# A change to a kernel

A Trainium2 kernel in raw Bass. Each change is traced through the code before it is run; then its result is given, and at the end why.

## The inputs

From the reference program:

~~~python
D_MODEL = 1024
BATCH = 1
SEQ = 512
DEPTH = 2
DEC_BATCH = 1
DEC_SEQ = 64
PAST_LEN = 128
CHUNK = 64
N_META = 16
HEAD_DIM = 64
N_Q_HEADS = 16
N_KV_HEADS = 2
GROUP = N_Q_HEADS // N_KV_HEADS
ROT_DIM = HEAD_DIM // 4
ROPE_THETA = 500000.0
WINDOW = 128
WIN_CHUNKS = WINDOW // CHUNK
ATTN_SCALE = HEAD_DIM ** -0.5
SC_WIDTH = D_MODEL
SC_K = 3
CF_WIDTH = D_MODEL
CF_K = 31
D_FF = 2816
FFN_K = 3
NORM_EPS = 1e-5
NEG_BIG = -1e30
Q_W = N_Q_HEADS * HEAD_DIM
KV_W = N_KV_HEADS * HEAD_DIM
IN_SIZES = (Q_W, KV_W, KV_W, SC_WIDTH, SC_WIDTH, SC_WIDTH, CF_WIDTH, CF_WIDTH, 3 * D_MODEL)
N_IN = sum(IN_SIZES)
IN_SPLITS = tuple(int(c) for c in np.cumsum(IN_SIZES)[:-1])
kernel_name = 'hybrid_streaming_swa_shortconv_conformer_step'
_drawn_inputs = setup_inputs
def setup_inputs(seed: int = 0) -> dict:
    key = jax.random.key(seed)
    ks = jax.random.split(key, 32)
    f32 = jnp.float32
    nrm = lambda k, shape, s: jax.random.normal(k, shape, f32) * s
    swa_cache = min(WINDOW, PAST_LEN)
    return {
        'x_prompt': nrm(ks[0], (BATCH, SEQ, D_MODEL), 1.0),
        'x_sample': nrm(ks[1], (DEC_BATCH, DEC_SEQ, D_MODEL), 1.0),
        'cache_k': nrm(ks[2], (DEPTH, DEC_BATCH, swa_cache, N_KV_HEADS, HEAD_DIM), 1.0),
        'cache_v': nrm(ks[3], (DEPTH, DEC_BATCH, swa_cache, N_KV_HEADS, HEAD_DIM), 1.0),
        'state_sc': nrm(ks[4], (DEPTH, DEC_BATCH, SC_K - 1, SC_WIDTH), 0.5),
        'state_cf': nrm(ks[5], (DEPTH, DEC_BATCH, CF_K - 1, CF_WIDTH), 0.5),
        'state_ffn': nrm(ks[6], (DEPTH, DEC_BATCH, FFN_K - 1, 2 * D_FF), 1.0),
        'meta_tokens': nrm(ks[7], (N_META, D_MODEL), 1.0),
        'norm1_g': 1.0 + nrm(ks[8], (DEPTH, D_MODEL), 0.02),
        'w_in': nrm(ks[9], (DEPTH, D_MODEL, N_IN), D_MODEL ** -0.5),
        'b_gate': nrm(ks[10], (DEPTH, 3 * D_MODEL), 0.02),
        'attn_sinks': nrm(ks[11], (DEPTH, N_Q_HEADS), 0.5),
        'w_attn_out': nrm(ks[12], (DEPTH, Q_W, D_MODEL), Q_W ** -0.5),
        'sc_conv_w': nrm(ks[13], (DEPTH, SC_K, SC_WIDTH), SC_K ** -0.5),
        'w_sc_out': nrm(ks[14], (DEPTH, SC_WIDTH, D_MODEL), SC_WIDTH ** -0.5),
        'cf_conv_w': nrm(ks[15], (DEPTH, CF_K, CF_WIDTH), CF_K ** -0.5),
        'cf_ln_g': 1.0 + nrm(ks[16], (DEPTH, CF_WIDTH), 0.02),
        'cf_ln_b': nrm(ks[17], (DEPTH, CF_WIDTH), 0.02),
        'w_cf_out': nrm(ks[18], (DEPTH, CF_WIDTH, D_MODEL), CF_WIDTH ** -0.5),
        'w_o': nrm(ks[19], (DEPTH, D_MODEL, D_MODEL), D_MODEL ** -0.5),
        'norm2_g': 1.0 + nrm(ks[20], (DEPTH, D_MODEL), 0.02),
        'w_up': nrm(ks[21], (DEPTH, D_MODEL, 2 * D_FF), D_MODEL ** -0.5),
        'ffn_conv_w': nrm(ks[22], (DEPTH, FFN_K, 2 * D_FF), FFN_K ** -0.5),
        'w_down': nrm(ks[23], (DEPTH, D_FF, D_MODEL), D_FF ** -0.5),
        'final_g': 1.0 + nrm(ks[24], (D_MODEL,), 0.02),
    }
def setup_inputs(seed=0):
    import zlib
    import numpy as np
    out = dict(_drawn_inputs(seed))
    spreads = {}
    factors = {'b_gate': 8.0,
     'attn_sinks': 24.42,
     'cf_ln_g': 5.374,
     'cf_ln_b': 6.213,
     'final_g': 23.278,
     'state_sc': 2.985,
     'norm2_g': 2.751}
    for name, (base, spread) in spreads.items():
        noise = np.random.default_rng([zlib.crc32(name.encode()), seed]).standard_normal(out[name].shape)
        drawn = base * np.exp(spread * noise) if base else spread * noise
        out[name] = __import__('jax').numpy.asarray(drawn.astype(out[name].dtype))
    for name, factor in factors.items():
        out[name] = (out[name] * factor).astype(out[name].dtype)
    return out
~~~

## The kernel

This version passes the check below. Parts that the changes do not touch are left out, as marked.

~~~python
import numpy as np
import concourse.bass as bass
from concourse import mybir
from contextlib import ExitStack
F32 = mybir.dt.float32
F32R = mybir.dt.float32r
ALU = mybir.AluOpType
ACT = mybir.ActivationFunctionType
AX = mybir.AxisListType
DEPTH, D_MODEL, SEQ, N_META, DEC_SEQ, CHUNK, WINDOW, PAST = 2, 1024, 512, 16, 64, 64, 128, 128
HEAD_DIM, N_HEADS, N_KV, ROT, THETA = 64, 16, 2, 16, 500000.0
D_FF, SC_K, CF_K, FFN_K, EPS = 2816, 3, 31, 3, 1e-5
TP = N_META + SEQ
TOK = TP + DEC_SEQ
HALF = TOK // 2
KT = D_MODEL // 128
FT = D_FF // 128
THIRDS = (8, 8, 6)
SCALE = HEAD_DIM ** -0.5
N_CHUNK = 1 + SEQ // CHUNK
CF_H, S_H = CF_K - 1, SC_K - 1
CF_IN, CF_OUT = 2 * CF_H + TOK, CF_H + TOK
S_IN, S_OUT = 2 * S_H + TOK, S_H + TOK
VEC = {}
VEC_N = 0
# ... lines 26 to 29 left out
CON = {}
# ... lines 31 to 35 left out
P_CF, P_Q, P_K, P_V, P_OA, P_SC, P_OS, P_OC, P_WO, P_FF = 0, 16, 24, 25, 26, 42, 66, 82, 98, 106
PANELS = 174
A_N1, A_CF, A_Q, A_K, A_V, A_OA, A_SC, A_OS, A_MEAN, A_VAR, A_OC, A_N2, A_FF, NA = \
    0, 1, 9, 17, 18, 19, 27, 35, 37, 40, 45, 53, 54, 76
D_CF, D_Q, D_K, D_V, D_OA, D_SC, D_OS, D_OC, D_WO, D_FF, ND = 0, 8, 16, 20, 22, 30, 46, 54, 62, 70, 116
CHUNKS = N_CHUNK + 1
O_KD, O_VV, O_QS, O_P, O_PT1, O_PT2, O_ON = 0, 1440, 3488, 4512, 6048, 7072, 8096
O_QR, O_TQ, O_SG = 4512, 6048, 7232
O_SQ, O_RT, O_MU, O_NT = 0, 1244, 1866, 2488
O_CT, O_CH, O_CV, O_BT = 0, 1184, 2376, 3564
O_HG, O_HU, O_GC, O_UC, O_PB = 0, 1192, 2384, 3572, 4760
N_SCRATCH = 8608
# ... lines 48 to 52 left out
def a_free(l, a):
    return l * NA + a + 1
# ... lines 55 to 58 left out
def d_ready(l, d):
    return l * ND + d + 3
def chunk_span(c):
    if isinstance(c, int):
        if c == CHUNKS - 1:
            return TP, TP, WINDOW + DEC_SEQ
        if c == 0:
            return 0, 0, N_META
        if c < 3:
            return N_META + CHUNK * (c - 1), 0, N_META + CHUNK * c
    return c * CHUNK + (N_META - CHUNK), c * CHUNK + (N_META - 3 * CHUNK), 3 * CHUNK
def it2(l, n, v):
    return l * 16 + n * 2 + (v - 4)
def v_blocks(j):
# ... lines 73 to 78 stand in the diff
    return c - 2
def encoder(nc, weights, xt, vecs, consts, final_g, kcache, vcache, cfhist, spill, y, kp, vp, scp, cfp, ffp, ks, vs):
    ctx = ExitStack()
    def sb(name, shape, dt=F32):
        return ctx.enter_context(nc.sbuf_tensor(name, shape, dt))
    def sem(name):
        return ctx.enter_context(nc.semaphore(name))
    xh, xl = sb("xn_hi", [128, KT, TOK], F32R), sb("xn_lo", [128, KT, TOK], F32R)
    bh, bl = sb("branch_hi", [128, KT, TOK], F32R), sb("branch_lo", [128, KT, TOK], F32R)
    X = sb("x_q_merged", [128, KT, TOK])
    raw = sb("raw", [128, 2, KT * 128])
    wh, wl = sb("w_hi", [128, 2, KT * 128], F32R), sb("w_lo", [128, 2, KT * 128], F32R)
    scr = sb("scratch", [128, N_SCRATCH])
# ... lines 92 to 96 left out
    mx, nm, ds_, es = (sb(n, [128, N_KV, 4]) for n in ("score_max", "neg_max", "sink_diff", "sink_exp"))
    sums, rinv = sb("exp_sums", [128, N_KV, 4]), sb("inv_den", [128, N_KV, 4])
    nsink = sb("neg_sink", [128, DEPTH * 8])
    with nc.sbuf_tensor("glu", [128, KT, CF_IN], F32) as G, nc.sbuf_tensor("cf_acc", [128, KT, CF_OUT], F32) as acc:
        pass
    with nc.sbuf_tensor("merged_hi", [128, KT, TOK], F32R) as mh, nc.sbuf_tensor("merged_lo", [128, KT, TOK], F32R) as ml:
        pass
    PS = ctx.enter_context(nc.psum_tensor("ps", [128, 8, 512], F32))
    def view(off, n):
        return scr[:, off:off + n]
    def slot(off, n, s):
        return scr[:, off + n * s:off + n * (s + 1)]
    KD = view(O_KD, 2 * 720).rearrange("p (v n) -> p v n", v=2)
    VV = view(O_VV, 2048).rearrange("p (c j n) -> p c j n", c=8, j=2)
    ident, ones = con[:, CON["ident"]:CON["ident"] + 128], con[:, CON["ones"]:CON["ones"] + 128]
    cos, sin = con[:, CON["cos"]:CON["cos"] + TOK], con[:, CON["sin"]:CON["sin"] + TOK]
    eps = con[:, CON["eps"]:CON["eps"] + 1]
    def f(ap):
        return ap.bitcast(F32)
# ... lines 116 to 120 left out
    def tile(t, m, a=0, n=None):
        n = t.shape[2] if n is None else n
        if isinstance(m, int) and isinstance(a, int):
            return t[:, m, a:a + n]
        return t[:, :, :].rearrange("p t n -> p (t n)")[:, bass.ds(m * t.shape[2] + a, n)]
    def a_tile(a, n=HALF):
        b = 2 * (a % 2)
        return PS[:, b:b + 2, 0:n]
    def d_tile(d, n=HALF):
        b = 4 + 2 * (d % 2)
        return PS[:, b:b + 2, 0:n]
# ... lines 132 to 138 left out
    a_out, d_out = sem("a_out"), sem("d_out")
# ... lines 140 to 149 left out
    sq_done, sq_used = sem("sq_done"), sem("sq_used")
# ... lines 151 to 159 left out
    qs_done = sem("qs_done")
    s_done = sem("s_done")
    nm_done = sem("nm_done")
    mx_done = sem("mx_done")
    es_done, p_done = sem("es_done"), sem("p_done")
    t_done = sem("t_done")
    pt1_done, pt2_done = sem("pt1_done"), sem("pt2_done")
    den_done, rinv_done = sem("den_done"), sem("rinv_done")
    o_done, on_done, ot_done = sem("o_done"), sem("on_done"), sem("ot_done")
    oh_done, ol_done = sem("oh_done"), sem("ol_done")
    tap_done = sem("tap_done")
    mg_done = sem("mg_done")
    mg_hi, mg_lo = sem("mg_hi"), sem("mg_lo")
# ... lines 173 to 176 left out
    ln_sub, ln_mul, ln_silu = sem("ln_sub"), sem("ln_mul"), sem("ln_silu")
# ... lines 178 to 182 left out
    ff_hi, ff_lo = sem("ff_hi"), sem("ff_lo")
    ff_tail_done = sem("ff_tail_done")
    yn_done = sem("yn_done")
    nsink_done = sem("nsink_done")
    carrier = sem("carrier")
    thirds, at = [], (0, P_FF, A_FF, D_FF)
# ... lines 189 to 195 stand in the diff
        sp.dma_start(X[:, :, :], xt).then_inc(inputs_in, 16)
        sp.dma_start(vec[:, :], vecs).then_inc(inputs_in, 16)
        sp.dma_start(con[:, :], consts).then_inc(inputs_in, 16)
        sp.dma_start(fg[:, :], final_g).then_inc(inputs_in, 16)
        for s in range(2):
            sp.dma_start(raw[:, s, :], weights[s, :, :]).then_inc(raw_in[s], 16)
        with sp.Fori(0, DEPTH * PANELS // 2) as i:
# ... lines 203 to 207 left out
    def _(pool):
# ... lines 209 to 288 left out
        pool.wait_ge(kv_out, DEPTH * 7 * 16)
        pool.wait_ge(tails_out, DEPTH * 32)
    @block.tensor
    def _(pe):
        def panel(w, s, out, nk, rh, rl, kwait=None):
            pe.wait_ge(lo_done, w + 1)
            for k in range(nk):
                if kwait:
                    pe.wait_ge(kwait[0], kwait[1] + k + 1)
                wk = slice(k * 128, k * 128 + 128)
                for j, (a, b) in enumerate(((wh, rh), (wh, rl), (wl, rh))):
                    for h in range(2):
# ... lines 301 to 377 stand in the diff
                         (xh, xl), (xh, xl), kwait=(nx_lo, l * 16) if j == 0 else None)
            with pe.Fori(0, 4) as i:
                for j in range(2):
                    pe.wait_ge(a_out, l * NA + i * 2 + (A_Q + j + 1))
                    panel(W + i * 2 + (P_Q + j), j, a_tile(A_Q + j), KT, xh, xl)
                for j in range(2):
                    pe.wait_ge(a_out, l * NA + i * 2 + (A_Q + j + 3))
                    pe.wait_ge(d_out, l * ND + i * 2 + (D_Q + j + 1))
                    for h in range(2):
                        last = nc.tensor.matmul(d_tile(D_Q + j)[:, h, :], con[:, CON["rot"]:CON["rot"] + 128],
# ... lines 388 to 394 left out
            for j, name in enumerate(("ka", "kar", "kb", "kbr")):
                pe.wait_ge(d_out, d_free(l, D_K + j))
                for h in range(2):
                    last = nc.tensor.matmul(d_tile(D_K + j)[:, h, :], con[:, CON[name]:CON[name] + 128],
                                            slot(O_QR, TOK, 0)[:, h * HALF:(h + 1) * HALF], start=True, stop=True)
                last.then_inc(krot_ps, 1)
            pe.wait_ge(a_out, a_ready(l, A_V))
            for j in range(2):
                pe.wait_ge(d_out, d_free(l, D_V + j))
                nc.tensor.sem_inc(carrier, 1)
                for b, (t0, n) in enumerate(v_blocks(j)):
                    last = nc.tensor.transpose(PS[0:n, 4 + 2 * ((D_V + j) % 2) + b // 4, 128 * (b % 4):128 * (b % 4) + 128],
                                               slot(O_QR, TOK, 1)[:, t0:t0 + n], ident)
                last.then_inc(vt_ps, 1)
            pe.wait_ge(a_out, a_ready(l, A_V))
# ... lines 410 to 420 stand in the diff
                for j in range(2):
                    pair(l, W + i * 4 + (P_OA + 2 * j), (i * 2 + (A_OA + j), A_OA + j), (i * 2 + (D_OA + j), D_OA + j),
                         (xh, xl), (bh, bl))
            with pe.Fori(0, 4) as i:
                for j in range(2):
                    w = W + i * 6 + (P_SC + 3 * j)
                    pe.wait_ge(a_out, l * NA + i * 2 + (A_SC + j + 1))
                    panel(w, j % 2, a_tile(A_SC + j), KT, xh, xl)
                    for e in range(2):
                        pe.wait_ge(d_out, l * ND + i * 4 + (D_SC + 2 * j + e + 1))
                        panel(w + (1 + e), (j + 1 + e) % 2, d_tile(D_SC + 2 * j + e), KT, xh, xl)
            def out_sc(i0, n, a0):
                def body(i):
                    for j in range(2):
                        pair(l, W + i * 4 + (P_OS + 4 * i0 + 2 * j), (i * 2 + (a0 + j), a0 + j),
                             (i * 2 + (D_OS + 2 * i0 + j), D_OS + j), (xh, xl), (bh, bl),
                             kwait=None)
                if n == 1:
                    body(0)
                else:
                    with pe.Fori(0, n) as i:
                        body(i)
            pe.wait_ge(sc_lo, l * KT + KT)
            out_sc(0, 1, A_OS)
            pe.wait_ge(a_out, a_free(l, A_MEAN))
            pe.wait_ge(tap_done, l * 248 + 248)
            for m in range(KT):
                for h in range(2):
                    last = nc.tensor.matmul(a_tile(A_MEAN, 311)[:, h, :], ones, acc[:, m, h * 311:(h + 1) * 311],
# ... lines 450 to 456 stand in the diff
                    pe.wait_ge(a_out, l * NA + i * 2 + (A_OC + j + 1))
                    panel(W + i * 4 + (P_OC + 2 * j), 0, a_tile(A_OC + j), KT, xh, xl)
# ... lines 459 to 498 stand in the diff
                nc.scalar.activation(xh[:, m, :], slot(O_NT, TOK, m % 3), ACT.Identity, bias=0.0, scale=col(l, g, m)) \
                    .then_inc(nx_hi, 1)
        def gate(a, j, b, used):
            act.wait_ge(d_out, used)
            nc.scalar.activation(halves(slot(O_SG, TOK, j)), a_tile(a), ACT.Sigmoid, bias=b).then_inc(a_out, 1)
        nc.scalar.sem_inc(a_out, 2)
        nc.scalar.sem_inc(p_done, 2)
        nc.scalar.sem_inc(pt1_done, 1)
        act.wait_ge(raw_in[0], 16)
        nc.scalar.activation(wh[:, 0, :], raw[:, 0, :], ACT.Copy).then_inc(hi_done, 1)
# ... lines 509 to 517 stand in the diff
                    step(W + i * 4, P_CF + 2 * j, 0)
                    gate(A_CF + j, j, 0.0, l * ND + i * 2 + (D_CF + j + 1))
                    step(W + i * 4, P_CF + 2 * j + 1, 1)
            with act.Fori(0, 4) as i:
                for j in range(2):
                    step(W + i * 2, P_Q + j, j)
                    act.wait_ge(d_out, l * ND + i * 2 + (D_Q + j + 1))
                    nc.scalar.activation(halves(slot(O_QR, TOK, j)), a_tile(A_Q + j), ACT.Copy).then_inc(a_out, 1)
            step(W, P_K, 0)
            act.wait_ge(qrot, l * KT + KT)
# ... lines 528 to 564 stand in the diff
                    gate(A_OA + j, j, col(l, "bg", i * 2 + j), l * ND + i * 2 + (D_OA + j + 1))
                    step(W + i * 4, P_OA + 2 * j + 1, 1)
            act.wait_ge(kv_out, l * 112 + 112)
            with act.Fori(0, 4) as i:
                for j in range(2):
                    step(W + i * 6, P_SC + 3 * j, j)
                    act.wait_ge(d_out, l * ND + i * 4 + (D_SC + 2 * j))
                    nc.scalar.activation(halves(slot(O_CT, TOK, j)), a_tile(A_SC + j), ACT.Copy).then_inc(a_out, 1)
                    step(W + i * 6, P_SC + 3 * j + 1, 1 - j)
                    step(W + i * 6, P_SC + 3 * j + 2, j)
                    act.wait_ge(d_out, l * ND + i * 4 + (D_SC + 2 * j + 1 + 3))
                    nc.scalar.activation(tile(bh, i * 2 + j), slot(O_BT, TOK, j), ACT.Copy).then_inc(sc_hi, 1)
            def out_sc(i0, n, a0):
                def body(i):
                    for j in range(2):
                        step(W + i * 4, P_OS + 4 * i0 + 2 * j, 0)
                        gate(a0 + j, j, col(l, "bg", i * 2 + (KT + 2 * i0 + j)), l * ND + i * 2 + (D_OS + 2 * i0 + j + 1))
                        step(W + i * 4, P_OS + 4 * i0 + 2 * j + 1, 1)
                if n == 1:
                    body(0)
                else:
                    with act.Fori(0, n) as i:
                        body(i)
            out_sc(0, 1, A_OS)
            act.wait_ge(mean_ps, l + 1)
# ... lines 590 to 596 stand in the diff
                act.wait_ge(ln_mul, l * KT + m + 1)
                nc.scalar.activation(acc[:, m, :], acc[:, m, :], ACT.Silu, bias=col(l, "lnb", m), scale=col(l, "lng", m)) \
                    .then_inc(ln_silu, 1)
            for m in range(KT):
                act.wait_ge(ln_silu, l * KT + m + 1)
                nc.scalar.activation(bh[:, m, 0:TP], acc[:, m, 0:TP], ACT.Copy)
                nc.scalar.activation(bh[:, m, TP:TOK], acc[:, m, TP + CF_H:CF_OUT], ACT.Copy).then_inc(cf_hi, 1)
            with act.Fori(0, 4) as i:
                for j in range(2):
                    step(W + i * 4, P_OC + 2 * j, 0)
                    gate(A_OC + j, j, col(l, "bg", i * 2 + (2 * KT + j)), l * ND + i * 2 + (D_OC + j + 1))
                    step(W + i * 4, P_OC + 2 * j + 1, 1)
# ... lines 609 to 618 stand in the diff
                    for j in range(2):
                        m = i * 2 + (t0 + j)
                        step(W + i * 4, p0 + 2 * j, 0)
                        act.wait_ge(ff_tap, l * (FT * 6) + i * 12 + (t0 * 6 + 6 * j + 6))
                        act.wait_ge(ff_tail_done, l * (2 * FT) + i * 4 + (2 * t0 + 2 * j))
                        for piece in PIECES:
                            o = after(piece[3], S_H)
                            last = nc.scalar.activation(slot(O_HG, S_IN, j)[:, o:o + piece[2]], a_piece(a0 + j, piece), ACT.Copy)
                        last.then_inc(a_out, 1)
                        step(W + i * 4, p0 + 2 * j + 1, 1)
                        act.wait_ge(ff_tap, l * (FT * 6) + i * 12 + (t0 * 6 + 6 * j + 3 + 12))
                        nc.scalar.activation(slot(O_GC, S_OUT, j), slot(O_GC, S_OUT, j), ACT.Silu).then_inc(ff_silu, 1)
                        act.wait_ge(ff_prod, l * FT + i * 2 + (t0 + j + 1))
                        src = slot(O_PB, S_OUT, j)
# ... lines 633 to 643 stand in the diff
        V = nc.vector
        def low(s):
            return V.tensor_tensor(wl[:, s, :], raw[:, s, :], f(wh[:, s, :]), ALU.subtract).then_inc(lo_done, 1)
        def step(wbase, off, s):
            dve.wait_ge(panel_done, wbase + (off + 1))
            dve.wait_ge(hi_done, wbase + (off + 3))
            low(s)
        def rsqrt(a_at, n, count):
            dve.wait_ge(a_out, a_at)
            V.reciprocal(view(O_RT, 2 * n), view(O_RT, 2 * n)).then_inc(rs_done, 1)
            dve.wait_ge(rs_done, count)
        def norm(l, a, nxb, g, count):
# ... lines 656 to 667 left out
        def taps(l, k, t0, t1):
            for t in range(t0, t1):
                src = tile(G, t, k, CF_OUT)
                if isinstance(k, int) and k == 0:
                    V.tensor_scalar(acc[:, t, :], src, col(l, "cfw", t * CF_K), None, ALU.mult).then_inc(tap_done, 1)
                else:
                    dve.wait_ge(tap_done, l * 248 + k * 8 + (t - 7))
                    V.scalar_tensor_tensor(acc[:, t, :], src, col(l, "cfw", k + t * CF_K), acc[:, t, :], ALU.mult, ALU.add) \
                        .then_inc(tap_done, 1)
# ... lines 677 to 699 left out
        with dve.Fori(0, DEPTH) as l:
# ... lines 701 to 732 left out
            for v in range(N_KV):
# ... lines 734 to 737 left out
                dve.wait_ge(d_out, d_ready(l, D_K + 2 * v + 1))
                V.tensor_tensor(KD[:, v, 0:TP], slot(O_TQ, TOK, 0)[:, 0:TP], slot(O_TQ, TOK, 1)[:, 0:TP], ALU.add)
                V.tensor_tensor(KD[:, v, TP + WINDOW:720], slot(O_TQ, TOK, 0)[:, TP:TOK], slot(O_TQ, TOK, 1)[:, TP:TOK],
                                ALU.add).then_inc(krot, 1)
                dve.wait_ge(krot, l * 2 + v + 1)
            for j in range(2):
                dve.wait_ge(vt_ps, l * 2 + j + 1)
                b0 = 4 + 2 * ((D_V + j) % 2)
                groups = (((0, 0, 4, 128, 0), (1, 0, 3, 128, 4)), ((0, 0, 4, 64, 1), (1, 0, 3, 64, 5), (1, 3, 1, 16, 0)))[j]
                for b, c0, n, rows, v0 in groups:
                    last = V.tensor_copy(VV[0:rows, v0:v0 + n, j, :],
# ... lines 749 to 802 stand in the diff
                    taps(l, i * 2 + (15 + j), 0, 4)
                    step(W + i * 4, P_OA + 2 * j + 1, 1)
                    dve.wait_ge(a_out, l * NA + i * 2 + (A_OA + j + 3))
                    V.tensor_tensor(halves(tile(X, i * 2 + j)), halves(slot(O_SG, TOK, j)), d_tile(D_OA + j),
                                    ALU.mult).then_inc(d_out, 1)
                    taps(l, i * 2 + (15 + j), 4, 8)
            dve.wait_ge(kv_out, l * 112 + 112)
            for j in range(2):
                V.memset(slot(O_CH, S_IN, j)[:, 0:S_H], 0.0).then_inc(sc_hist, 1)
            with dve.Fori(0, 4) as i:
                for j in range(2):
# ... lines 814 to 820 left out
                    for piece in PIECES:
                        o = after(piece[3], S_H)
                        last = V.tensor_tensor(ch[:, o:o + piece[2]], slot(O_CT, TOK, j)[:, piece[3]:piece[3] + piece[2]],
# ... lines 824 to 831 left out
                    for piece in PIECES:
                        o = piece[3] + (S_H if piece[3] >= TP else 0)
                        last = V.tensor_tensor(bt[:, piece[3]:piece[3] + piece[2]], cv[:, o:o + piece[2]],
# ... lines 835 to 845 left out
                def body(i):
                    for j in range(2):
                        step(W + i * 4, P_OS + 4 * i0 + 2 * j, 0)
                        step(W + i * 4, P_OS + 4 * i0 + 2 * j + 1, 1)
                        dve.wait_ge(a_out, l * NA + i * 2 + (a0 + j + 3))
                        merge(i * 2 + (2 * i0 + j), j, D_OS + j, l * ND + i * 2 + (D_OS + 2 * i0 + j + 3))
# ... lines 852 to 933 left out
    at = np.cumsum([0, q, kv, kv] + [D_MODEL] * 8)
# ... lines 935 to 959 left out
        t0 = 0
# ... lines 961 to 1046 left out
~~~

## The check

Each version is built for the chip and then run in the instruction-level simulator with its race detector on. The run must end, and the outputs must be finite and agree with the reference within bounds. A version can fail by a data race, a semaphore race, a deadlock, NaN or inf, wrong values, a read of memory that it has not written, or a refusal by the build. The simulator fills memory that was never written with NaN and refuses most reads of bytes that still belong to an earlier tile. The race detector takes semaphore waits and drains, with what follows from them, as order. Queue order serves between TensorE's matmuls and transposes, except in the row-tile case below; on another engine it does not order a compute instruction's write after an earlier compute instruction's read, whatever the distance. It also counts as data races, when nothing orders them, two engines on one PSUM bank and 32-partition quadrant, reads included; two matmuls from different row tiles of one tiling mode into one bank and quadrant; and two Pool instructions in which different Q7 cores both read or both write the same 16 partitions, the cores being counted from each operand's start partition. A wait on an engine's compute instruction covers its earlier compute instructions. Most reads of SBUF or PSUM bytes last written under another tensor's name are refused, padding included.

## Change 1, to the kernel above

~~~diff
--- before.py
+++ after.py
@@ -73,6 +73,8 @@
     if j == 0:
         return [(0, 128)] + [(chunk_span(c)[1], 128) for c in range(3, N_CHUNK)]
     return [(chunk_span(c)[1] + 128, CHUNK) for c in range(3, N_CHUNK)] + [(TP, DEC_SEQ), (128, N_META)]
+def has(c):
+    return not isinstance(c, int) or 0 <= c < CHUNKS
 def v_tile(c):
     if isinstance(c, int):
         return 7 if c == CHUNKS - 1 else max(c - 2, 0)
@@ -189,7 +191,6 @@
     for n in THIRDS:
         thirds.append((at[0], n, at[1], at[2], at[3]))
         at = (at[0] + n, at[1] + 2 * n + KT, at[2] + n, at[3] + n + KT)
-    FF_PER, SC_TAPS = FT, KT
     block = ctx.enter_context(nc.Block())
     @block.sync
     def _(sp):
@@ -301,77 +302,110 @@
                         last = nc.tensor.matmul(out[:, h, :], a[:, s, wk], b[:, k, h * HALF:(h + 1) * HALF],
                                                 start=(k == 0 and j == 0), stop=(k == nk - 1 and j == 2))
             last.then_inc(panel_done, 1)
-        def sum_squares(l, a, base, n, t):
-            pe.wait_ge(a_out, a_free(l, a))
-            for m in range(KT):
-                pe.wait_ge(sq_done, base + m + 1)
-                for h in range(2):
-                    last = nc.tensor.matmul(a_tile(a, n)[:, h, :], ones, slot(O_SQ, 622, m % 2)[:, h * n:(h + 1) * n],
-                                            start=(m == 0), stop=(m == KT - 1))
-                last.then_inc(sq_used, 1)
+        def sum_squares(l, a, base, n, m, s):
+            first, final = isinstance(m, int) and m == 0, isinstance(m, int) and m == KT - 1
+            if first:
+                pe.wait_ge(a_out, a_free(l, a))
+            pe.wait_ge(sq_done, base + m + 1)
+            for h in range(2):
+                last = nc.tensor.matmul(a_tile(a, n)[:, h, :], ones, slot(O_SQ, 622, s)[:, h * n:(h + 1) * n],
+                                        start=first, stop=final)
+            last.then_inc(sq_used, 1)
+        def residual(l, w, d, nk, rh, rl, kwait, norm):
+            def body(i):
+                for j in range(2):
+                    pe.wait_ge(d_out, l * ND + i * 2 + (d + j + 1))
+                    panel(l * PANELS + i * 2 + (w + j), j, d_tile(d + j), nk, rh, rl, kwait=kwait if j == 0 else None)
+                    if norm is not None and (j or not isinstance(i, int)):
+                        sum_squares(*norm, HALF, i * 2 + (j - 1), 1 - j)
+            body(0)
+            with pe.Fori(1, 4) as i:
+                body(i)
+            if norm is not None:
+                sum_squares(*norm, HALF, KT - 1, 1)
         def pair(l, w, a, d, rg, ro, kwait=None):
             pe.wait_ge(a_out, a_free(l, a[0]))
             panel(w, 0, a_tile(a[1]), KT, *rg, kwait=kwait)
             pe.wait_ge(d_out, d_free(l, d[0]))
             panel(w + 1, 1, d_tile(d[1]), KT, *ro)
-        def attention(l, c, n):
-            q0, k0, nk = chunk_span(c)
+        def scores(l, c, n, v):
+            k0, nk = chunk_span(c)[1:]
+            it = l * 20 + n * 2 + v
+            pe.wait_ge(qs_done, it + 1)
+            pe.wait_ge(p_done, it + 1)
+            for i in range(4):
+                keys = KD[:, v, k0:k0 + nk] if isinstance(k0, int) else \
+                    view(O_KD, 1440)[:, bass.ds(k0 + 720 * v, nk)]
+                last = nc.tensor.matmul(PS[:, 2 * v + i // 2, 256 * (i % 2):256 * (i % 2) + nk],
+                                        view(O_QS + 512 * v + 128 * i, 128), keys, start=True, stop=True)
+            last.then_inc(s_done, 1)
+        def turn(l, c, n, v):
+            nk = chunk_span(c)[2]
+            n1, n2 = min(nk, 128), max(nk - 128, 0)
+            it = l * 20 + n * 2 + v
+            pe.wait_ge(p_done, it + 3)
+            pe.wait_ge(pt1_done, it + 1)
+            if n2:
+                pe.wait_ge(pt2_done, it2(l, n, v) + 1)
+            for i in range(4):
+                P = view(O_P + 768 * v + 192 * i, 192)
+                last = nc.tensor.transpose(PS[0:n1, 4, 128 * i:128 * i + 128], P[:, 0:n1], ident)
+                if n2:
+                    last = nc.tensor.transpose(PS[0:n2, 5, 128 * i:128 * i + 128], P[:, 128:nk], ident)
+            last.then_inc(t_done, 1)
+        def values(l, c, n, v):
+            nk = chunk_span(c)[2]
             n1, n2 = min(nk, 128), max(nk - 128, 0)
             vt = v_tile(c)
-            for v in range(N_KV):
-                it = l * 20 + n * 2 + v
-                pe.wait_ge(qs_done, it + 1)
-                pe.wait_ge(p_done, it + 1)
-                for i in range(4):
-                    keys = KD[:, v, k0:k0 + nk] if isinstance(k0, int) else \
-                        view(O_KD, 1440)[:, bass.ds(k0 + 720 * v, nk)]
-                    last = nc.tensor.matmul(PS[:, 2 * v + i // 2, 256 * (i % 2):256 * (i % 2) + nk],
-                                            view(O_QS + 512 * v + 128 * i, 128), keys, start=True, stop=True)
-                last.then_inc(s_done, 1)
-            for v in range(N_KV):
-                it = l * 20 + n * 2 + v
-                pe.wait_ge(p_done, it + 3)
-                pe.wait_ge(pt1_done, it + 1)
-                if n2:
-                    pe.wait_ge(pt2_done, it2(l, n, v) + 1)
-                for i in range(4):
-                    P = view(O_P + 768 * v + 192 * i, 192)
-                    last = nc.tensor.transpose(PS[0:n1, 4, 128 * i:128 * i + 128], P[:, 0:n1], ident)
-                    if n2:
-                        last = nc.tensor.transpose(PS[0:n2, 5, 128 * i:128 * i + 128], P[:, 128:nk], ident)
-                last.then_inc(t_done, 1)
-                pe.wait_ge(pt1_done, it + 2)
-                if n2:
-                    pe.wait_ge(pt2_done, it2(l, n, v) + 2)
-                pe.wait_ge(on_done, it + 1)
-                for i in range(4):
-                    for j, (nn, o) in enumerate(((n1, O_PT1), (n2, O_PT2))):
-                        if nn:
-                            if isinstance(vt, int):
-                                vals = VV[0:nn, vt, j, 64 * v:64 * v + 64]
-                            else:
-                                vals = scr[0:nn, bass.ds(vt * 256 + (O_VV + 128 * j + 64 * v), 64)]
-                            last = nc.tensor.matmul(PS[:, 6, 64 * i:64 * i + 64],
-                                                    scr[0:nn, o + 512 * v + 128 * i:o + 512 * v + 128 * i + 128], vals,
-                                                    start=(i == 0 and j == 0), stop=(j == (1 if n2 else 0)),
-                                                    skip_group_check=True)
-                last.then_inc(o_done, 1)
-            for v in range(N_KV):
-                it = l * 20 + n * 2 + v
-                pe.wait_ge(on_done, it + 2)
-                pe.wait_ge(ol_done, it + 1)
-                for j in range(2):
-                    last = nc.tensor.transpose(PS[:, 7, 128 * j:128 * j + 128],
-                                               view(O_ON + 256 * v + 128 * j, 128), ident)
-                last.then_inc(ot_done, 1)
+            it = l * 20 + n * 2 + v
+            pe.wait_ge(pt1_done, it + 2)
+            if n2:
+                pe.wait_ge(pt2_done, it2(l, n, v) + 2)
+            pe.wait_ge(on_done, it + 1)
+            for i in range(4):
+                for j, (nn, o) in enumerate(((n1, O_PT1), (n2, O_PT2))):
+                    if nn:
+                        if isinstance(vt, int):
+                            vals = VV[0:nn, vt, j, 64 * v:64 * v + 64]
+                        else:
+                            vals = scr[0:nn, bass.ds(vt * 256 + (O_VV + 128 * j + 64 * v), 64)]
+                        last = nc.tensor.matmul(PS[:, 6, 64 * i:64 * i + 64],
+                                                scr[0:nn, o + 512 * v + 128 * i:o + 512 * v + 128 * i + 128], vals,
+                                                start=(i == 0 and j == 0), stop=(j == (1 if n2 else 0)),
+                                                skip_group_check=True)
+            last.then_inc(o_done, 1)
+        def turn_back(l, n, v):
+            it = l * 20 + n * 2 + v
+            pe.wait_ge(on_done, it + 2)
+            pe.wait_ge(ol_done, it + 1)
+            for j in range(2):
+                last = nc.tensor.transpose(PS[:, 7, 128 * j:128 * j + 128], view(O_ON + 256 * v + 128 * j, 128), ident)
+            last.then_inc(ot_done, 1)
+        def attention(l, n):
+            if has(n):
+                scores(l, n, n, 0)
+            if has(n - 2):
+                values(l, n - 2, n - 2, 1)
+            if has(n - 1):
+                turn(l, n - 1, n - 1, 0)
+            if has(n - 2):
+                turn_back(l, n - 2, 0)
+            if has(n):
+                scores(l, n, n, 1)
+            if has(n - 1):
+                values(l, n - 1, n - 1, 0)
+                turn(l, n - 1, n - 1, 1)
+            if has(n - 2):
+                turn_back(l, n - 2, 1)
         nc.tensor.sem_inc(sq_used, 2)
         nc.tensor.sem_inc(s_done, 2)
         nc.tensor.sem_inc(t_done, 2)
         nc.tensor.sem_inc(o_done, 2)
         pe.wait_ge(inputs_in, 64)
+        for m in range(KT):
+            sum_squares(0, A_N1, 0, HALF, m, m % 2)
         with pe.Fori(0, DEPTH) as l:
             W = l * PANELS
-            sum_squares(l, A_N1, l * 24, HALF, X)
             with pe.Fori(0, 4) as i:
                 for j in range(2):
                     pair(l, W + i * 4 + (P_CF + 2 * j), (i * 2 + (A_CF + j), A_CF + j), (i * 2 + (D_CF + j), D_CF + j),
@@ -410,11 +444,12 @@
             pe.wait_ge(d_out, d_ready(l, D_V + 1))
             pe.wait_ge(cache_in, l * 32 + 32)
             pe.wait_ge(krot, l * 2 + 2)
-            for c in range(3):
-                attention(l, c, c)
-            with pe.Fori(3, N_CHUNK) as c:
-                attention(l, c, c)
-            attention(l, CHUNKS - 1, CHUNKS - 1)
+            for n in range(5):
+                attention(l, n)
+            with pe.Fori(5, N_CHUNK) as n:
+                attention(l, n)
+            for n in range(N_CHUNK, CHUNKS + 2):
+                attention(l, n)
             pe.wait_ge(ol_done, l * 20 + 21)
             nc.tensor.sem_inc(carrier, 1)
             with pe.Fori(0, 4) as i:
@@ -450,7 +485,8 @@
                                             start=(m == 0), stop=(m == KT - 1))
             last.then_inc(mean_ps, 1)
             out_sc(1, 1, A_MEAN + 1)
-            sum_squares(l, A_VAR, l * 24 + 8, 311, acc)
+            for m in range(KT):
+                sum_squares(l, A_VAR, l * 24 + 8, 311, m, m % 2)
             out_sc(2, 2, A_VAR + 1)
             with pe.Fori(0, 4) as i:
                 for j in range(2):
@@ -459,40 +495,37 @@
                     pe.wait_ge(d_out, l * ND + i * 2 + (D_OC + j + 1))
                     panel(W + i * 4 + (P_OC + 2 * j + 1), 1, d_tile(D_OC + j), KT, bh, bl,
                           kwait=(cf_lo, l * KT) if j == 0 else None)
-            with pe.Fori(0, 4) as i:
-                for j in range(2):
-                    pe.wait_ge(d_out, l * ND + i * 2 + (D_WO + j + 1))
-                    panel(W + i * 2 + (P_WO + j), j, d_tile(D_WO + j), KT, mh, ml,
-                          kwait=(mg_lo, l * KT) if j == 0 else None)
-            sum_squares(l, A_N2, l * 24 + 16, HALF, X)
+            residual(l, P_WO, D_WO, KT, mh, ml, (mg_lo, l * KT), (l, A_N2, l * 24 + 16))
             for t0, n, p0, a0, d0 in thirds:
                 with pe.Fori(0, n // 2) as i:
                     for j in range(2):
                         pair(l, W + i * 4 + (p0 + 2 * j), (i * 2 + (a0 + j), a0 + j), (i * 2 + (d0 + j), d0 + j),
                              (xh, xl), (xh, xl), kwait=(nx_lo, l * 16 + 8) if j == 0 else None)
-                with pe.Fori(0, 4) as i:
-                    for j in range(2):
-                        pe.wait_ge(d_out, l * ND + i * 2 + (d0 + n + j + 1))
-                        panel(W + i * 2 + (p0 + 2 * n + j), j, d_tile(d0 + n + j), n, bh, bl,
-                              kwait=(ff_lo, l * FT + t0) if j == 0 else None)
-        sum_squares(DEPTH, A_N1, DEPTH * 24, HALF, X)
+                residual(l, p0 + 2 * n, d0 + n, n, bh, bl, (ff_lo, l * FT + t0),
+                         (l + 1, A_N1, (l + 1) * 24) if t0 + n == FT else None)
     @block.scalar
     def _(act):
         def step(wbase, off, s):
             act.wait_ge(panel_done, wbase + (off + 1))
             act.wait_ge(raw_in[s], wbase * 8 + ((off - s) // 2 + 2) * 16)
             nc.scalar.activation(wh[:, s, :], raw[:, s, :], ACT.Copy).then_inc(hi_done, 1)
-        def squares(base, src, n, waits):
-            for m in range(KT):
-                waits(m)
-                act.wait_ge(sq_used, base + m + 1)
-                nc.scalar.activation(slot(O_SQ, 622, m % 2)[:, 0:n], src(m), ACT.Square).then_inc(sq_done, 1)
+        def square(base, m, s, src, n):
+            act.wait_ge(sq_used, base + m + 1)
+            nc.scalar.activation(slot(O_SQ, 622, s)[:, 0:n], src, ACT.Square).then_inc(sq_done, 1)
+        def residual(l, w, d, norm):
+            def body(i):
+                for j in range(2):
+                    step(l * PANELS + i * 2, w + j, j)
+                    if norm is not None:
+                        act.wait_ge(d_out, l * ND + i * 2 + (d + j + 3))
+                        square(norm, i * 2 + j, j, tile(X, i * 2 + j), TOK)
+            with act.Fori(0, 4) as i:
+                body(i)
         def root(l, a, base, n):
             act.wait_ge(sq_used, base + KT + 2)
             nc.scalar.activation(halves(view(O_RT, 2 * n)), a_tile(a, n), ACT.Sqrt, bias=eps, scale=1.0 / D_MODEL) \
                 .then_inc(a_out, 1)
         def norm(l, a, sqb, nxb, g):
-            squares(sqb, lambda m: X[:, m, :], TOK, lambda m: None)
             root(l, a, sqb, HALF)
             for m in range(KT):
                 act.wait_ge(nx_mul, nxb + m + 1)
@@ -509,9 +542,10 @@
         act.wait_ge(raw_in[1], 16)
         nc.scalar.activation(wh[:, 1, :], raw[:, 1, :], ACT.Copy).then_inc(hi_done, 1)
         act.wait_ge(inputs_in, 64)
+        for m in range(KT):
+            square(0, m, m % 2, X[:, m, :], TOK)
         with act.Fori(0, DEPTH) as l:
             W = l * PANELS
-            act.wait_ge(d_out, l * ND + 2)
             norm(l, A_N1, l * 24, l * 16, "g1")
             with act.Fori(0, 4) as i:
                 for j in range(2):
@@ -528,37 +562,47 @@
             nc.scalar.activation(halves(slot(O_QR, TOK, 0)), a_tile(A_K), ACT.Copy).then_inc(a_out, 1)
             step(W, P_V, 1)
             nc.scalar.activation(halves(slot(O_QR, TOK, 1)), a_tile(A_V), ACT.Copy).then_inc(a_out, 1)
-            def attention(c, n):
-                q0, k0, nk = chunk_span(c)
-                n1 = min(nk, 128)
+            def exps(n, v):
+                nk = chunk_span(n)[2]
+                it = l * 20 + n * 2 + v
+                act.wait_ge(nm_done, 2 * it + 2)
+                act.wait_ge(rinv_done, it + 1)
+                nc.scalar.activation(es[:, v, :], ds_[:, v, :], ACT.Exp).then_inc(es_done, 1)
+                act.wait_ge(t_done, it + 1)
+                for i in range(4):
+                    last = nc.scalar.activation(view(O_P + 768 * v + 192 * i, nk),
+                                                PS[:, 2 * v + i // 2, 256 * (i % 2):256 * (i % 2) + nk], ACT.Exp,
+                                                bias=nm[:, v, i:i + 1], scale=SCALE, accum_out=sums[:, v, i:i + 1])
+                last.then_inc(p_done, 1)
+            def copy_first(n, v):
+                n1 = min(chunk_span(n)[2], 128)
+                it = l * 20 + n * 2 + v
+                act.wait_ge(t_done, it + 3)
+                act.wait_ge(o_done, it + 1)
+                nc.scalar.activation(scr[0:n1, O_PT1 + 512 * v:O_PT1 + 512 * v + 512], PS[0:n1, 4, :], ACT.Copy) \
+                    .then_inc(pt1_done, 1)
+            def outputs_hi(n, v):
+                q0 = chunk_span(n)[0]
+                act.wait_ge(ot_done, l * 20 + n * 2 + v + 1)
+                src = PS[:, 7, 0:256].rearrange("p (t n) -> p t n", n=64)
+                dst = bh[:, 4 * v:4 * v + 4, q0:q0 + 64] if isinstance(q0, int) else bh[:, 4 * v:4 * v + 4, bass.ds(q0, 64)]
+                nc.scalar.activation(dst, src, ACT.Copy).then_inc(oh_done, 1)
+            def attention(n):
                 for v in range(N_KV):
-                    it = l * 20 + n * 2 + v
-                    act.wait_ge(nm_done, 2 * it + 2)
-                    act.wait_ge(rinv_done, it + 1)
-                    nc.scalar.activation(es[:, v, :], ds_[:, v, :], ACT.Exp).then_inc(es_done, 1)
-                    act.wait_ge(t_done, it + 1)
-                    for i in range(4):
-                        last = nc.scalar.activation(view(O_P + 768 * v + 192 * i, nk),
-                                                    PS[:, 2 * v + i // 2, 256 * (i % 2):256 * (i % 2) + nk], ACT.Exp,
-                                                    bias=nm[:, v, i:i + 1], scale=SCALE, accum_out=sums[:, v, i:i + 1])
-                    last.then_inc(p_done, 1)
-                for v in range(N_KV):
-                    it = l * 20 + n * 2 + v
-                    act.wait_ge(t_done, it + 3)
-                    act.wait_ge(o_done, it + 1)
-                    nc.scalar.activation(scr[0:n1, O_PT1 + 512 * v:O_PT1 + 512 * v + 512], PS[0:n1, 4, :], ACT.Copy) \
-                        .then_inc(pt1_done, 1)
-                for v in range(N_KV):
-                    it = l * 20 + n * 2 + v
-                    act.wait_ge(ot_done, it + 1)
-                    src = PS[:, 7, 0:256].rearrange("p (t n) -> p t n", n=64)
-                    dst = bh[:, 4 * v:4 * v + 4, q0:q0 + 64] if isinstance(q0, int) else bh[:, 4 * v:4 * v + 4, bass.ds(q0, 64)]
-                    nc.scalar.activation(dst, src, ACT.Copy).then_inc(oh_done, 1)
-            for c in range(3):
-                attention(c, c)
-            with act.Fori(3, N_CHUNK) as c:
-                attention(c, c)
-            attention(CHUNKS - 1, CHUNKS - 1)
+                    if has(n - 1):
+                        copy_first(n - 1, v)
+                    if has(n - 2) and v == 0:
+                        outputs_hi(n - 2, v)
+                    if has(n):
+                        exps(n, v)
+                    if has(n - 2) and v == 1:
+                        outputs_hi(n - 2, v)
+            for n in range(5):
+                attention(n)
+            with act.Fori(5, N_CHUNK) as n:
+                attention(n)
+            for n in range(N_CHUNK, CHUNKS + 2):
+                attention(n)
             with act.Fori(0, 4) as i:
                 for j in range(2):
                     step(W + i * 4, P_OA + 2 * j, 0)
@@ -590,7 +634,9 @@
             nc.scalar.activation(halves(view(O_MU, 622)), a_tile(A_MEAN, 311), ACT.Copy, scale=1.0 / D_MODEL) \
                 .then_inc(a_out, 1)
             out_sc(1, 1, A_MEAN + 1)
-            squares(l * 24 + 8, lambda m: acc[:, m, :], 622, lambda m: act.wait_ge(ln_sub, l * KT + m + 1))
+            for m in range(KT):
+                act.wait_ge(ln_sub, l * KT + m + 1)
+                square(l * 24 + 8, m, m % 2, acc[:, m, :], CF_OUT)
             root(l, A_VAR, l * 24 + 8, 311)
             out_sc(2, 2, A_VAR + 1)
             for m in range(KT):
@@ -609,10 +655,7 @@
                     act.wait_ge(mg_done, l * 16 + i * 2 + (8 + j + 1))
                     act.wait_ge(tails_out, l * 32 + 32)
                     nc.scalar.activation(tile(mh, i * 2 + j), tile(X, i * 2 + j), ACT.Copy).then_inc(mg_hi, 1)
-            with act.Fori(0, 4) as i:
-                for j in range(2):
-                    step(W + i * 2, P_WO + j, j)
-            act.wait_ge(d_out, d_ready(l, D_WO + 7))
+            residual(l, P_WO, D_WO, l * 24 + 16)
             norm(l, A_N2, l * 24 + 16, l * 16 + 8, "g2")
             for t0, n, p0, a0, d0 in thirds:
                 with act.Fori(0, n // 2) as i:
@@ -633,11 +676,7 @@
                         nc.scalar.activation(tile(bh, i * 2 + j, 0, TP), src[:, 0:TP], ACT.Copy)
                         nc.scalar.activation(tile(bh, i * 2 + j, TP, DEC_SEQ), src[:, TP + S_H:S_OUT], ACT.Copy) \
                             .then_inc(ff_hi, 1)
-                with act.Fori(0, 4) as i:
-                    for j in range(2):
-                        step(W + i * 2, p0 + 2 * n + j, j)
-        act.wait_ge(d_out, DEPTH * ND + 2)
-        squares(DEPTH * 24, lambda m: X[:, m, :], TOK, lambda m: None)
+                residual(l, p0 + 2 * n, d0 + n, (l + 1) * 24 if t0 + n == FT else None)
         root(DEPTH, A_N1, DEPTH * 24, HALF)
     @block.vector
     def _(dve):
@@ -749,54 +788,74 @@
                                          PS[0:rows, b0 + b, 128 * c0:128 * (c0 + n)].rearrange("p (t n) -> p t n", n=128))
                 last.then_inc(d_out, 1)
             dve.wait_ge(d_out, d_ready(l, D_V + 1))
-            def attention(c, n):
-                q0, k0, nk = chunk_span(c)
-                n2 = max(nk - 128, 0)
-                for v in range(N_KV):
-                    it = l * 20 + n * 2 + v
-                    dve.wait_ge(s_done, it + 3)
-                    sc = PS[:, 2 * v:2 * v + 2, :].rearrange("p b (i n) -> p (b i) n", i=2)[:, :, 0:nk]
-                    V.tensor_reduce(mx[:, v, :], sc, AX.X, ALU.max).then_inc(mx_done, 1)
-                    dve.wait_ge(mx_done, it + 1)
-                    dve.wait_ge(p_done, it + 1)
-                    ns = nsink[:, bass.ds(l * 8 + 4 * v, 4)]
-                    V.scalar_tensor_tensor(nm[:, v, :], mx[:, v, :], -SCALE, ns, ALU.mult, ALU.min).then_inc(nm_done, 1)
-                    dve.wait_ge(nm_done, 2 * it + 1)
-                    V.tensor_tensor(ds_[:, v, :], nm[:, v, :], ns, ALU.subtract).then_inc(nm_done, 1)
-                    taps(l, k_attn(n), 4 * v, 4 * v + 4)
-                for v in range(N_KV):
-                    it = l * 20 + n * 2 + v
-                    dve.wait_ge(p_done, it + 3)
-                    V.tensor_tensor(sums[:, v, :], sums[:, v, :], es[:, v, :], ALU.add).then_inc(den_done, 1)
-                    dve.wait_ge(den_done, it + 1)
-                    dve.wait_ge(on_done, it)
-                    V.reciprocal(rinv[:, v, :], sums[:, v, :]).then_inc(rinv_done, 1)
+            def maxima(n, v):
+                nk = chunk_span(n)[2]
+                it = l * 20 + n * 2 + v
+                dve.wait_ge(s_done, it + 3)
+                sc = PS[:, 2 * v:2 * v + 2, :].rearrange("p b (i n) -> p (b i) n", i=2)[:, :, 0:nk]
+                V.tensor_reduce(mx[:, v, :], sc, AX.X, ALU.max).then_inc(mx_done, 1)
+                dve.wait_ge(mx_done, it + 1)
+                dve.wait_ge(p_done, it + 1)
+                ns = nsink[:, bass.ds(l * 8 + 4 * v, 4)]
+                V.scalar_tensor_tensor(nm[:, v, :], mx[:, v, :], -SCALE, ns, ALU.mult, ALU.min).then_inc(nm_done, 1)
+                dve.wait_ge(nm_done, 2 * it + 1)
+                V.tensor_tensor(ds_[:, v, :], nm[:, v, :], ns, ALU.subtract).then_inc(nm_done, 1)
+            def copy_rest(n, v):
+                n2 = max(chunk_span(n)[2] - 128, 0)
+                it = l * 20 + n * 2 + v
+                if n2:
                     dve.wait_ge(t_done, it + 3)
-                    if n2:
-                        dve.wait_ge(o_done, it + 1)
-                        V.tensor_copy(scr[0:n2, O_PT2 + 512 * v:O_PT2 + 512 * v + 512], PS[0:n2, 5, :]).then_inc(pt2_done, 1)
-                    dve.wait_ge(rinv_done, it + 3)
-                    dve.wait_ge(o_done, it + 3)
-                    V.tensor_tensor(view(O_ON + 256 * v, 256).rearrange("p (i n) -> p i n", i=4),
-                                    PS[:, 6, 0:256].rearrange("p (i n) -> p i n", i=4),
-                                    rinv[:, v, :].rearrange("p (i o) -> p i o", o=1).to_broadcast([128, 4, 64]),
-                                    ALU.mult).then_inc(on_done, 1)
-                for v in range(N_KV):
-                    it = l * 20 + n * 2 + v
-                    dve.wait_ge(oh_done, it + 1)
-                    src = PS[:, 7, 0:256].rearrange("p (t n) -> p t n", n=64)
-                    if isinstance(q0, int):
-                        dst, hi_ = bl[:, 4 * v:4 * v + 4, q0:q0 + 64], bh[:, 4 * v:4 * v + 4, q0:q0 + 64]
-                    else:
-                        dst, hi_ = bl[:, 4 * v:4 * v + 4, bass.ds(q0, 64)], bh[:, 4 * v:4 * v + 4, bass.ds(q0, 64)]
-                    V.tensor_tensor(dst, src, f(hi_), ALU.subtract).then_inc(ol_done, 1)
-            def k_attn(n):
-                return n + 5
-            for c in range(3):
-                attention(c, c)
-            with dve.Fori(3, N_CHUNK) as c:
-                attention(c, c)
-            attention(CHUNKS - 1, CHUNKS - 1)
+                    dve.wait_ge(o_done, it + 1)
+                    V.tensor_copy(scr[0:n2, O_PT2 + 512 * v:O_PT2 + 512 * v + 512], PS[0:n2, 5, :]).then_inc(pt2_done, 1)
+            def denominators(n, v):
+                it = l * 20 + n * 2 + v
+                dve.wait_ge(p_done, it + 3)
+                V.tensor_tensor(sums[:, v, :], sums[:, v, :], es[:, v, :], ALU.add).then_inc(den_done, 1)
+                dve.wait_ge(den_done, it + 1)
+                V.reciprocal(rinv[:, v, :], sums[:, v, :]).then_inc(rinv_done, 1)
+            def norm_outputs(n, v):
+                it = l * 20 + n * 2 + v
+                dve.wait_ge(rinv_done, it + 3)
+                dve.wait_ge(o_done, it + 3)
+                V.tensor_tensor(view(O_ON + 256 * v, 256).rearrange("p (i n) -> p i n", i=4),
+                                PS[:, 6, 0:256].rearrange("p (i n) -> p i n", i=4),
+                                rinv[:, v, :].rearrange("p (i o) -> p i o", o=1).to_broadcast([128, 4, 64]),
+                                ALU.mult).then_inc(on_done, 1)
+            def outputs_lo(n, v):
+                q0 = chunk_span(n)[0]
+                dve.wait_ge(oh_done, l * 20 + n * 2 + v + 1)
+                src = PS[:, 7, 0:256].rearrange("p (t n) -> p t n", n=64)
+                at = slice(q0, q0 + 64) if isinstance(q0, int) else bass.ds(q0, 64)
+                V.tensor_tensor(bl[:, 4 * v:4 * v + 4, at], src, f(bh[:, 4 * v:4 * v + 4, at]), ALU.subtract) \
+                    .then_inc(ol_done, 1)
+            def attention(n):
+                if has(n):
+                    maxima(n, 0)
+                if has(n - 2):
+                    denominators(n - 2, 1)
+                    norm_outputs(n - 2, 1)
+                if has(n - 1):
+                    copy_rest(n - 1, 0)
+                if has(n):
+                    taps(l, n + 5, 0, 4)
+                if has(n - 2):
+                    outputs_lo(n - 2, 0)
+                if has(n):
+                    maxima(n, 1)
+                if has(n - 1):
+                    denominators(n - 1, 0)
+                    norm_outputs(n - 1, 0)
+                    copy_rest(n - 1, 1)
+                if has(n):
+                    taps(l, n + 5, 4, 8)
+                if has(n - 2):
+                    outputs_lo(n - 2, 1)
+            for n in range(5):
+                attention(n)
+            with dve.Fori(5, N_CHUNK) as n:
+                attention(n)
+            for n in range(N_CHUNK, CHUNKS + 2):
+                attention(n)
             with dve.Fori(0, 4) as i:
                 for j in range(2):
                     step(W + i * 4, P_OA + 2 * j, 0)
~~~

### Trace

1. Hunks in order, facts only.
 - `has(c)` is new: true for a loop register, otherwise `0 <= c < 10`. `FF_PER, SC_TAPS` goes.
 - PE: `sum_squares` now takes one tile `m`; `residual` interleaves panels with squares; `attention` splits into `scores`, `turn`, `values`, `turn_back`, pipelined over chunks (PSUM banks 0-7; `p_done`, `pt1_done`, `pt2_done`, `on_done`, `ol_done`).
 - PE: the first norm's squares move before the layer loop. The attention loops become 0..4, Fori 5..8, then 9..11.
 - ACT: `square` and `residual` replace `squares`; `exps`, `copy_first` and `outputs_hi` replace the three loops of `attention`.
 - DVE: `maxima`, `copy_rest`, `denominators`, `norm_outputs`, `outputs_lo`, reordered. `dve.wait_ge(on_done, it)` before the reciprocal is gone.

2. Opening squares. ACT runs `square(0, m, m % 2, ...)` after `inputs_in` 64, with `sq_used >= m + 1`; PE seeds `sq_used` with 2. For m=0 and m=1 the wait is met by the seed. For m=2 it needs 3, which PE's tile 0 gives. PE waits `sq_done >= m + 1`. At m=7 ACT needs 8 = 2 + 6, so tile 5, the last reader of slot 1, is done. The slot is 622 wide and TOK is 592. `root` in layer 0 waits `sq_used >= 0 + 8 + 2` = 10, which is 2 + 8. All counts agree.

3. Loop ranges. CHUNKS is 10, so n runs 0..11. In the Fori 5..8, n-2 is 3..6, and `chunk_span` of a register gives the 192-key form that holds for c >= 3. At n=9 the static c=9 gives `TP, TP, 192`; n=9's n-1=8 and n-2=7 are static and reach the final return of `chunk_span` with the same form. At n=4, n-2 is 2, with 144 keys. Each stage visits its `it` values in rising order: `values` does (n-2,1) then (n-1,0), and `norm_outputs` does the same.

4. PSUM reuse. Bank 4: `turn` waits `pt1_done >= it + 1`, which with the seed of 1 means the copy of `it - 1` is done. Bank 5: `pt2_done >= it2 + 1` serves the same purpose from chunk 2 on. Bank 6: `on_done >= it + 1` means the norm of `it - 1`. Bank 7: `ol_done >= it + 1` means `outputs_lo` of `it - 1`, itself behind `oh_done`. Banks 0-3: `p_done >= it + 1` means the exps of `it - 2`, the same v. No bank is left open.

5. The removed `on_done` wait. Does the reciprocal overwrite `rinv[:, v, :]` while the norm of the previous chunk still reads it? `denominators` first issues the add with `den_done`, then `dve.wait_ge(den_done, it + 1)`. The add for `it` is later on DVE than the norm of `it - 2`, and a wait on an engine's compute instruction covers its earlier compute instructions. The read is ordered.

6. What must `exps` wait for? `act.wait_ge(rinv_done, it + 1)` stands unchanged. The seed of `rinv_done` is not printed, but `dve.wait_ge(rinv_done, it + 3)` just after the reciprocal of `it` fixes it: below 2 the passing version would hang there, and above 2 the wait would not cover its own reciprocal. With 2, `it + 1` asks for reciprocals 0..`it - 2`: `exps(n, v)` needs `denominators(n-1, v)`.
 - v=0: `denominators(n-1, 0)` is in DVE trip n, after `maxima(n, 1)`.
 - v=1: `denominators(n-1, 1)` is in DVE trip n+1, after `maxima(n+1, 0)`, since a trip calls `denominators(n - 2, 1)`.
 So `exps(n, 1)` on ACT depends on DVE entering trip n+1. Does DVE's trip n need anything behind `exps(n, 1)`?

7. Trips 0 and 1 by hand. Trip 0: `maxima(0,0)`, `maxima(0,1)`; exps for it=0 and 1 need `rinv_done` 1 and 2, met by the seed. Trip 1: `exps(1,0)`, it=2, needs 3, so reciprocal 0 from `denominators(0,0)`, after `maxima(1,1)`. That needs `scores(1,1)`, which waits `p_done >= 4`, exps 0 and 1. PE's path there is `scores(1,0)`, `turn(0,0)`, `scores(1,1)`, none behind `exps(1,0)`. `exps(1,1)`, it=3, needs 4, so reciprocal 1, from `denominators(0,1)` in DVE trip 2. DVE's trip 1 ends without `outputs_lo` (`has(-1)` is false), so it goes on to `maxima(2,0)`, whose `scores(2,0)` needs `p_done >= 5`, exps 0..2, available. Trip 1 completes.

8. Trip 2. DVE: `maxima(2,0)`, `denominators(0,1)`, `norm_outputs(0,1)` after PE's `values(0,1)`, `copy_rest(1,0)` (empty, 80 keys), taps, `outputs_lo(0,0)`. ACT issues `outputs_hi(0,0)` before `exps(2,0)`, so this last is fed. Then `maxima(2,1)`, `denominators(1,0)`, `norm_outputs(1,0)`, taps, and `outputs_lo(0,1)`, which waits `oh_done >= 2`. ACT's v=1 half runs `copy_first(1,1)`, then `exps(2,1)`, and only then `outputs_hi(0,1)`, which raises `oh_done` to 2.

9. `exps(2,1)`: it = 5, `rinv_done >= 6` = 2 + 4, reciprocals 0..3. Reciprocal 3 is `denominators(1,1)`, called in DVE trip 3 as `denominators(n - 2, 1)`. DVE is held in trip 2 at `oh_done >= 2`. `oh_done` cannot carry a seed: the wait `it + 1` directly pairs with `outputs_hi` of `it`, and a seed would let it pass before the bh write. ScalarE and VectorE are strict FIFO as the Trainium skill's PSUM page states, and here the blocking waits sit in each engine's own program. Thus ACT waits for DVE trip 3, and DVE trip 2 waits for ACT's instruction after that wait. No other engine increments either semaphore in the printed lines. The cycle is closed.

10. Remaining places. `residual` and the later squares come after attention in layer 0, so they are not reached. In a residual trip, PE's delayed square (`i*2 + (j-1)`) follows a panel and ACT waits `d + j + 3`, the merged X tile; no earlier fault there.

11. Weighing. The opening squares and bank reuse close on printed waits. The cycle in step 9 is independent of timing and occurs at chunk 2 of layer 0. The forecast is a hang, found by the simulator stopping. The small doubt is the unseen seeds, which the printed pairings fix at 2 and 0.

Verdict before the run: it deadlocks (chance of passing: 4 in 100).

### Result

The version deadlocked.

~~~text
DeadlockException: Deadlock detected!
simulate(): machine quiescent with 20 timeline(s) still parked — deadlock:
  Core 0: DVE waits for ACT, ACT waits for DVE.
  The program has branches, so an instruction said to be still to come may never run.
  Core 0: DVE is stuck at I-7688 (TensorTensor, kernel.py:829): oh_done (Sem145)
~~~

## Trying a fix

Step 9 found it: `oh_done` is where DVE is stuck in `outputs_lo(0, 1)`, I-7688, and the likely counterpart on ACT is `rinv_done >= 6` in `exps(2, 1)`. ACT must issue `outputs_hi(n - 2, 1)` before that wait; only the order is wrong.

~~~diff
--- before.py
+++ after.py
@@ -592,10 +592,8 @@
                     if has(n - 1):
                         copy_first(n - 1, v)
-                    if has(n - 2) and v == 0:
+                    if has(n - 2):
                         outputs_hi(n - 2, v)
                     if has(n):
                         exps(n, v)
-                    if has(n - 2) and v == 1:
-                        outputs_hi(n - 2, v)
             for n in range(5):
                 attention(n)
~~~

`outputs_hi(n - 2, 1)` needs `turn_back(n - 2, 1)`, whose chain uses `exps(n - 1, 1)` and copies already issued, never `exps(n, 1)`. DVE then leaves trip n, runs `maxima(n + 1, 0)` on the available `exps(n, 0)`, and supplies the missing reciprocal. Counts and space stay the same. The residual loops were hidden behind the hang; their printed waits pair, but left-out Pool and scratch accesses leave some doubt. Chance of passing: 83 in 100.

The patched version passed the check.

The run confirms that the reordered ACT trip ends and passes the whole check; it was not run on a chip. The patch cures the fault by removing the cycle, with no wait added or dropped. It gives up no overlap: `exps(n, 1)` waits for the reciprocal of `denominators(n - 1, 1)`, which DVE issues in trip n + 1, after `outputs_lo(n - 2, 1)`, and that step already needs `outputs_hi(n - 2, 1)` and PE's `turn_back(n - 2, 1)`. The pipeline over chunks stays.

## Why change 1 failed

An engine runs its program in order, so a wait must not stand ahead of the instruction that its producer needs first. The rule comes from the code's own waits. Before the change, a DVE trip computed both reciprocals of its chunk before either `outputs_lo` step, so the next chunk's `exps` asked for nothing later.

A chip would hang too (not run): the Trainium skill's page on debugging hangs lists an unsatisfiable set of semaphore waits as a usual cause.

The trace in hindsight. The forecast before the first run was right. Steps 6 and 9 decided it: both hold. They inferred the seeds of `rinv_done` and `oh_done` from paired waits, because the seeding lines are left out, and both runs agree with that reading. The `wait_ge(on_done, it)` removed in step 5 and the `residual` squares of step 10 were not settled by the deadlocked run. The patched version keeps both as the change left them, and it passed.

To carry over. When a loop over chunks is turned into a software pipeline across engines, write each engine's trip as an ordered list. For every wait, check that the producing call does not come after a wait that needs something behind the first one, using the stage offsets (n, n - 1, n - 2) of both engines.
